# A change to a kernel

A Trainium2 kernel in raw Bass for eight cores. Each change is traced through the code before it is run; then its result is given, and at the end why.

## The inputs

From the reference program:

~~~python
D_MODEL = 1024
BATCH = 2
SEQ = 16384
DEPTH = 1
HEAD_DIM = 128
DIL_PAIRS = ((128, 1), (512, 4), (2048, 16))
A_HEADS_PER_GROUP = 2
A_HEADS = A_HEADS_PER_GROUP * len(DIL_PAIRS)
B_Q_HEADS = 4
B_KV_HEADS = 2
B_WINDOW = 128
M_HEADS = 4
N_MEM = 256
D_FF = 2816
ROPE_THETA = 10000.0
BLOCK = 128
EPS = 1e-6
NEG_INF = -1e30
A_WIDTH = A_HEADS * HEAD_DIM
A_OUT = A_HEADS_PER_GROUP * HEAD_DIM
B_WIDTH = B_Q_HEADS * HEAD_DIM
B_KV_WIDTH = B_KV_HEADS * HEAD_DIM
M_WIDTH = M_HEADS * HEAD_DIM
D_IN = 3 * A_WIDTH + B_WIDTH + 2 * B_KV_WIDTH + M_WIDTH
IN_SPLITS = tuple(np.cumsum([A_WIDTH, A_WIDTH, A_WIDTH, B_WIDTH, B_KV_WIDTH, B_KV_WIDTH]).tolist())
kernel_name = "hybrid_dilated_swa_sink_memory_macaron"
def setup_inputs(seed: int = 0) -> dict:
    key = jax.random.key(seed)
    ks = jax.random.split(key, 24)
    f = jnp.float32
    def w(k, shape, fan_in):
        return jax.random.normal(k, (DEPTH,) + shape, f) * fan_in ** -0.5
    def gain(k):
        return 1.0 + 0.1 * jax.random.normal(k, (DEPTH, D_MODEL), f)
    return {
        "x": jax.random.normal(ks[0], (BATCH, SEQ, D_MODEL), f),
        "mem": jax.random.normal(ks[1], (BATCH, N_MEM, D_MODEL), f),
        "ffn1_norm_pre": gain(ks[2]),
        "ffn1_w_in": w(ks[3], (D_MODEL, 2 * D_FF), D_MODEL),
        "ffn1_w_out": w(ks[4], (D_FF, D_MODEL), D_FF),
        "ffn1_norm_post": gain(ks[5]),
        "mix_norm_pre": gain(ks[6]),
        "w_in": w(ks[7], (D_MODEL, D_IN), D_MODEL),
        "sinks": 0.5 * jax.random.normal(ks[8], (DEPTH, B_Q_HEADS), f),
        "mem_norm": gain(ks[9]),
        "w_mem_kv": w(ks[10], (D_MODEL, 2 * M_WIDTH), D_MODEL),
        "w_gate": w(ks[11], (D_MODEL, 3 * D_MODEL), D_MODEL),
        "b_gate": 0.01 * jax.random.normal(ks[12], (DEPTH, 3 * D_MODEL), f),
        "w_o_a": w(ks[13], (A_OUT, D_MODEL), A_OUT),
        "w_o_b": w(ks[14], (B_WIDTH, D_MODEL), B_WIDTH),
        "w_o_m": w(ks[15], (M_WIDTH, D_MODEL), M_WIDTH),
        "w_out": w(ks[16], (D_MODEL, D_MODEL), D_MODEL),
        "mix_norm_post": gain(ks[17]),
        "ffn2_norm_pre": gain(ks[18]),
        "ffn2_w_in": w(ks[19], (D_MODEL, 2 * D_FF), D_MODEL),
        "ffn2_w_out": w(ks[20], (D_FF, D_MODEL), D_FF),
        "ffn2_norm_post": gain(ks[21]),
    }
~~~

## The kernel

This version passes the check below. Parts that the changes do not touch are left out, as marked.

~~~python
import contextlib
import numpy as np
import concourse.bass as bass
import concourse.mybir as mybir
from concourse.bass_utils import run_bass_kernel_spmd
F32 = mybir.dt.float32
BF16 = mybir.dt.bfloat16
ALU = mybir.AluOpType
AF = mybir.ActivationFunctionType
D = 1024
DFF = 2816
NF = 22
TT = 512
NHALO = 4
NOWN = 8
NTILE = NHALO + NOWN
NTOK = NTILE * TT
# ... lines 18 to 72 left out
def kv_uses(i, full):
    s = [("av0", ("v", i, 1, 3))] if full else []
    s += [("av1", ("v", i, 2, 3))]
    s += [("bv", ("v", i, 3, 3)), ("ak0", ("proj", i, "k1", 1))] if full else []
    s += [("ak1", ("proj", i, "k2", 1))]
    s += [("bk", ("proj", i, "k3", 1))] if full else []
    return s
def piece_uses():
# ... lines 81 to 83 left out
    for i in range(NHALO, NTILE):
        s += kv_uses(i, True)
        s += [("aq0", ("proj", i, "q", 3)), ("aq1", ("proj", i, "q", 5)), ("bq", ("proj", i, "q", 9)), ("mq", ("proj", i, "q", 13))]
        if i + 1 < NTILE:
            s += ffn_uses(1, (i + 1,))
        before = ffn_uses(2, (i - 1,)) if i > NHALO else []
# ... lines 90 to 106 left out
    def tick(self, event, by=1):
        self.now += by
        self.at[event] = self.now
        return self.sem, by
class Queue:
# ... lines 112 to 114 left out
    def wait_ge(self, signal, event):
        if signal.counted is None:
            return
        value = signal.counted[event]
        if self.passed.get(signal, 0) < value:
            self.e.wait_ge(signal.sem, value)
            self.passed[signal] = value
def carve(base, lo, dt, chunks, width=TT):
    size = chunks * width * (4 if dt == F32 else 2)
    ap = base[:, lo // 2:(lo + size) // 2]
    if dt == F32:
        ap = ap.bitcast(F32)
    return ap.rearrange("p (c t) -> p c t", t=width)
class Memory:
    def __init__(self, nc, st):
# ... lines 130 to 137 left out
        self.csd = nc.dram_tensor("cs", [NTILE, 128, 2 * TT], F32, kind="ExternalInput").ap()
# ... lines 139 to 152 left out
        self.masks = sb("masks_sb", [128, NMASK], BF16)
        self.gains = sb("gains_sb", [128, 7, 8], F32)
        self.ghalf = sb("ghalf_sb", [128, 2, 8], F32)
        self.bgate = sb("bgate_sb", [128, 24], F32)
        self.esink = sb("esink_sb", [128, 4], F32)
        self.hb = sb("hb_sb", [128, 1], F32)
        U = [sb("U%d" % k, [128, 8, TT], F32) for k in range(2)]
        self.R = sb("R", [128, 4, TT], F32)
        self.XN = [sb("XN%d" % k, [128, 8, TT], BF16) for k in range(3)]
        self.acc = {k: sb("acc" + k, [128, TT], F32) for k in "ms"}
        self.sq = {k: sb("sq" + k, [128, 2, TT], BF16) for k in "ms"}
        self.rstd = {k: sb("rstd_" + k, [128, TT], F32) for k in "pq"}
        self.mkT = sb("mkT", [128, 4, 256], BF16)
        self.mv = sb("mv", [128, 2, 4, 129], BF16)
        self.rden = sb("rden", [128, 2, 4], F32)
        self.wslot = [sb("wslot%d" % s, [128, SLOT], BF16) for s in range(NSLOT)]
        self.sg = sb("sg", [128, 2, TT], F32)
        self.Pb = sb("Pb", [128, 4, TT], BF16)
        self.ra = sb("ra", [128, 2, TT], F32)
        hid = sb("hid", [128, NF * TT], BF16)
        att = sb("att", [128, 16 * TT], BF16)
        ring = sb("ring", [128, 19466], BF16)
        pair = st.enter_context(nc.psum_tensor("ps67", [128, 2, TT], F32))
        self.ps = [st.enter_context(nc.psum_tensor("ps%d" % k, [128, TT], F32))[:] for k in range(6)] + [pair[:, 0, :], pair[:, 1, :]]
        self.pair = pair[:]
        self.hid = [carve(hid, 0, BF16, NF), carve(ring, 16384, BF16, NF)]
        self.merged, self.th, self.gacc, self.gtmp = [], [], [], []
        for base in (hid, ring):
            self.merged.append(carve(base, 0, BF16, 8))
            self.th.append(carve(base, 8192, F32, 3))
# ... lines 183 to 189 stand in the diff
        self.memn = carve(att, 8192, BF16, 8, 256)
        self.U = [U[0][:], U[1][:], carve(att, 0, F32, 8)]
        self.cst = {"A": self.sg[:], "B": self.Pb[:].rearrange("p c t -> p (c t)").bitcast(F32).rearrange("p (c t) -> p c t", t=TT)}
        self.K, self.V = {}, {}
        for s in range(5):
            self.K[2, s] = carve(ring, 4096 * s, BF16, 2)
            self.V[2, s] = carve(ring, 4096 * s + 2048, BF16, 4, 256)
        for s in range(2):
            self.K[1, s] = carve(ring, 20480 + 4096 * s, BF16, 2)
            self.V[1, s] = carve(ring, 20480 + 4096 * s + 2048, BF16, 4, 256)
        for g, lo in ((0, 28672), (3, 33792)):
            w = VW[g]
            self.K[g, 0] = carve(ring, lo, BF16, 2)
            self.K[g, "p"] = carve(ring, lo + 2048, BF16, 2, 128)
            self.V[g, 0] = carve(ring, lo + 2560, BF16, 4, 2 * w)
            self.V[g, "p"] = carve(ring, lo + 2560 + 16 * w, BF16, 1, 2 * w)
    def piece_f32(self, nm):
        used = self.used[nm]
        return self.wf[128 * self.offs[nm]:128 * (self.offs[nm] + used)].rearrange("(p n) -> p n", n=used)
    def piece_bf16(self, nm):
        return self.wsc[self.pid[nm]][:, 0:self.used[nm]]
VW = {0: 128, 1: 128, 2: 128, 3: 129}
STRIDED = {0: False, 1: True, 2: True, 3: False}
LOOK = 2
LAG = 2
QHEADS = (("aq0", 512, 4, True), ("aq1", 256, 2, True), ("bq", 512, 4, True), ("mq", 512, 4, False))
MAIN = (0, 1, 2, 3, 6, 7)
MAIN_FFN = (0, 1, 2, 3)
AUX = (4, 5)
U_MIX, U_X, U_HALO = 0, 1, 2
# ... lines 220 to 224 left out
def in_blocks(ap):
    return ap.rearrange("p (c n) -> p n c", c=4)
# ... lines 227 to 250 left out
class Walk:
# ... lines 252 to 260 left out
    def next_bank(self):
        b = self.main_pool[self.banks_taken % len(self.main_pool)]
        self.banks_taken += 1
        return b
    def next_aux(self):
        return AUX[self.rotate("aux", 2)[1]]
    def rotate(self, what, n):
        k = self.turn.get(what, 0)
        self.turn[what] = k + 1
        return k, k % n
# ... lines 271 to 277 left out
    def piece_loads(self, upto):
        pass
    def piece_begins(self, k):
        pass
    def cast_background(self):
        pass
# ... lines 284 to 289 left out
    def run_phase(self, main, sides=(), cast=None):
        pace = [[g, rates, 0.0] for g, rates in sides]
        for label in main:
            self.casts_due += (cast or {}).get(label, 0.0)
# ... lines 294 to 301 left out
    def drain(self, g):
        for _ in g:
            pass
    def schedule(self):
# ... lines 306 to 309 left out
        self.run_phase(self.ffn(1, [0, 1], [0, 1], second), [(third, {"in6": 2, "in7": 1, "in8": 1, "in9": 1, "in10": 1, "out": 1})],
                       cast={"out": 0.15})
# ... lines 312 to 316 left out
        self.run_phase(self.ffn(1, [2], [2]), [(post, {"in": 1.6, "out": 1.6})], cast={"in": 0.14, "out": 0.14})
# ... lines 318 to 323 left out
        self.run_phase(self.ffn(1, [3], [0]), [(post, {"in": 1.25, "out": 1.25})], cast={"in": 0.14, "out": 0.14})
# ... lines 325 to 329 left out
        self.run_phase(self.ffn(1, [4], [1]), [(post, {"in": 1.25, "out": 1.25})], cast={"in": 0.14, "out": 0.14})
# ... lines 331 to 340 left out
        for i in range(NHALO, NTILE - 1):
# ... lines 342 to 348 left out
            if own:
                sides.append((mixed, {"in": 0.75, "out": 0.65}))
            self.run_phase(self.ffn(1, [i + 1], [U_X]), sides, cast={"in": 0.15, "out": 0.15} if first else {"in": 0.25, "out": 0.25})
            post = self.post_steps("post1", i + 1, U_X, (i + 1) % 3)
            if own:
                self.drain(mixed)
                self.run_phase(self.ffn(2, [i - 1], [U_MIX]), [(att, {"in": 0.7, "out": 0.6}), (post, {"in": 0.75, "out": 0.65})], cast={"in": 0.2})
# ... lines 356 to 362 left out
            if i + 2 < NTILE:
                pre = self.pre_steps("pre1", i + 2, U_X, (i + 2) % 3)
                if own:
                    self.load_x(i + 2, U_X, "kept")
                    sides.append((pre, {"gate": 0.5, "wout": 1}))
# ... lines 368 to 371 left out
            self.run_phase(self.merge(i), sides, cast={"gate": 0.12, "wout": 0.12})
# ... lines 373 to 401 left out
    def finish(self):
        pass
    def start_loads(self):
        pass
    def const_loads(self):
        pass
    def value_ones(self):
        pass
    def load_x(self, i, u, after):
        pass
    def load_cs(self, i, which):
        pass
    def load_mem(self):
        pass
    def store_y(self, i, u):
        pass
    def save_prev(self, i, g):
        pass
# ... lines 420 to 422 left out
    def ffn_up(self, w, ts, second=None):
        for j in range(11):
            wt = self.next_piece("f%d_in%d" % (w, j))
            for t, i in enumerate(ts):
                if second is not None and t == 1 and j == 0:
                    self.drain(second)
                for half in range(2):
                    f = 2 * j + half
                    bg, bu = self.next_bank(), self.next_bank()
                    self.ffn_in(w, i, t, f, wt, bg, bu, self.rotate("silu", 2)[1])
                    if second is not None and j == 0 and t == 0:
# ... lines 434 to 436 left out
    def ffn_down(self, w, ts, us):
        for o in range(8):
            wt = self.next_piece("f%d_out%d" % (w, o))
            for t, i in enumerate(ts):
                b = self.next_bank()
                yield from self.ffn_out(w, i, t, o, wt, b, us[t])
    def ffn_in(self, w, i, t, f, wt, bg, bu, k):
        pass
# ... lines 445 to 447 left out
    def add_square(self, which, norm, c):
        pass
    def split_sum(self, which, norm):
        pass
    def sum_products(self, which, norm, b, ncols):
        pass
    def stat_fin(self, which, norm, b, ncols):
        pass
    def statistics(self, which, norm, ncols=TT):
# ... lines 457 to 465 left out
    def post_steps(self, norm, i, u, xn):
# ... lines 467 to 470 left out
        for c in range(8):
# ... lines 472 to 474 left out
            if xn is not None:
                self.post_square(norm, i, u, c - 1)
            yield
        if xn is not None:
# ... lines 479 to 484 left out
        after = (NEXT_NORM[norm], i)
# ... lines 486 to 495 left out
    def late_square(self, norm, i, u, c):
        pass
# ... lines 498 to 502 left out
    def residual(self, norm, i, r):
        pass
    def keep(self, norm, i, u):
        pass
    def post_chunk(self, norm, i, u, c):
        pass
    def square_chunk(self, norm, u, c, after, ncols):
        pass
    def pre_steps(self, norm, i, u, xn, ncols=TT):
# ... lines 512 to 517 left out
    def norm_steps(self, norm, i, u, xn, ncols=TT):
# ... lines 519 to 522 left out
    def norm_chunk(self, norm, i, u, xn, c, ncols):
        pass
    def kv_proj(self, i, cst, groups, flush=True):
        full = len(groups) > 1
        if full:
            w = self.next_piece("av0")
            for g in (0, 1):
                yield from self.proj_v(i, w, 512, 256 * g, g)
        w = self.next_piece("av1")
        yield from self.proj_v(i, w, 256, 0, 2)
        if full:
            w = self.next_piece("bv")
            yield from self.proj_v(i, w, 256, 0, 3)
            w = self.next_piece("ak0")
            for hd in range(4):
                g, hh = hd // 2, hd % 2
                self.proj_fm(i, w, 512, hd * 128, cst, self.m.K[g, kslot(g, i)][:, hh, :], ("k%d" % g, hh), STRIDED[g])
                yield "qk"
        w = self.next_piece("ak1")
        for hh in range(2):
            self.proj_fm(i, w, 256, hh * 128, cst, self.m.K[2, kslot(2, i)][:, hh, :], ("k2", hh), True)
            yield "qk"
        if full:
            w = self.next_piece("bk")
            for hh in range(2):
                self.proj_fm(i, w, 256, hh * 128, cst, self.m.K[3, 0][:, hh, :], ("k3", hh), False)
                yield "qk"
        if flush:
            self.rope_flush()
            yield "qk"
    def proj_v(self, i, w, ncols, col0, g):
        for tb in range(4):
            self.proj_v_block(i, w, ncols, col0, g, tb, self.next_bank())
            yield "v"
    rope_waiting = None
# ... lines 558 to 575 stand in the diff
    def project(self, i):
        yield from self.kv_proj(i, "A", (0, 1, 2, 3), flush=False)
        at = 0
        for nm, ncols, nh, rope in QHEADS:
            w = self.next_piece(nm)
            for hd in range(nh):
                self.proj_fm(i, w, ncols, hd * 128, "A" if rope else None, self.m.qT[:, at, :], ("q", at), 2 <= at < 6)
                at += 1
                yield "qk"
    def merge(self, i):
        for o in range(8):
            w = self.next_piece("go%d" % o)
            for br in range(3):
                bg, bp = self.next_bank(), self.next_bank()
                self.gate(i, br, o, w, bg, bp, self.rotate("th", 3)[1], o % 2)
                yield "gate"
        for mm in range(2):
            w = self.next_piece("wout%d" % mm)
            for o4 in range(4):
                self.mix_out(i, 4 * mm + o4, w, self.next_bank())
                yield "wout"
    def gate(self, i, br, o, w, bg, bp, k, k2):
        pass
    def mix_out(self, i, o, w, b):
        pass
    def attention(self, i):
        flat = []
        for name, h, n in attention_groups():
            for u in range(n):
                flat.append((name, h, u, u == 0, u == n - 1))
        staged, late = [], []
        def values():
# ... lines 608 to 614 left out
            if last:
                t = self.rotate("otm", 2)[1] if name in "bm" else None
                self.head_end(i, name, h, t)
                if name in "bm":
                    late.append([LAG, (name, h, t)])
            return last
        for idx, (name, h, u, first, last) in enumerate(flat):
            b = self.next_aux()
            k = self.rotate("P", 4)[1]
# ... lines 624 to 626 left out
            staged.append((name, h, u, first, last, k))
# ... lines 628 to 640 left out
    def score_unit(self, i, name, h, u, b, k):
        pass
    def mask_unit(self, i, name, h, u, first, last, k):
        pass
    def value_unit(self, i, name, h, u, k, first, last):
        pass
    def head_end(self, i, name, h, t):
        pass
    def transposes(self, i, name, h, t, b):
        pass
    def mem_main(self):
        w = self.next_piece("mem0")
        for h in range(4):
            self.mem_key(h, w, self.next_bank())
            yield "mem"
        w = self.next_piece("mem1")
        for tb in range(2):
            self.mem_value(tb, w, self.next_bank())
            yield "mem"
    def mem_key(self, h, w, b):
        pass
    def mem_value(self, tb, w, b):
        pass
class TensorProgram(Walk):
    def __init__(self, queue, mem, sig):
        super().__init__(queue, mem, sig)
        self.emptied = {}
    def piece_begins(self, k):
        self.q.wait_ge((self.s.first if k < NDIRECT else self.s.slot)[k % NSLOT], ("piece", k))
    def bank_empty(self, b):
        if b in self.emptied:
            self.q.wait_ge(*self.emptied[b])
    def sum_products(self, which, norm, b, ncols):
        q, m, s = self.q, self.m, self.s
        self.bank_empty(b)
        q.wait_ge(s.dve, "ones_s")
        q.wait_ge(s.dve, ("split", which, norm))
        q.e.matmul(m.ps[b][:, 0:ncols], lhsT=m.ones_s[:], rhs=m.sq[which][:, 1, 0:ncols], start=True, stop=False)
        q.e.matmul(m.ps[b][:, 0:ncols], lhsT=m.ones_s[:], rhs=m.sq[which][:, 0, 0:ncols], start=False, stop=True) \
            .then_inc(*s.pe.tick(("sum", which, norm)))
        self.emptied[b] = (s.act, ("ln", norm))
    def ffn_in(self, w, i, t, f, wt, bg, bu, k):
        q, m, s = self.q, self.m, self.s
        wg = wt[:, 0:2048].rearrange("p (c n) -> p c n", n=256)
        wu = wt[:, 2048:4096].rearrange("p (c n) -> p c n", n=256)
        half = f % 2
        xn = m.XN[i % 3]
        self.bank_empty(bg)
        for c in range(8):
            q.wait_ge(s.dve, ("xn", "pre%d" % w, i, c))
            ins = q.e.matmul(m.ps[bg], lhsT=wg[:, c, half * 128:(half + 1) * 128], rhs=xn[:, c, :], start=(c == 0), stop=(c == 7))
        ins.then_inc(*s.pe.tick(("gate_up", w, i, f)))
        self.emptied[bg] = (s.dve, ("gated_up", w, i, f))
        self.bank_empty(bu)
        for c in range(8):
            ins = q.e.matmul(m.ps[bu], lhsT=wu[:, c, half * 128:(half + 1) * 128], rhs=xn[:, c, :], start=(c == 0), stop=(c == 7))
        ins.then_inc(*s.pe.tick(("up", w, i, f)))
        self.emptied[bu] = (s.dve, ("hid", w, i, f))
    def ffn_out(self, w, i, t, o, wt, b, u):
        q, m, s = self.q, self.m, self.s
        wo = wt[:, 0:NF * 128].rearrange("p (c n) -> p c n", n=128)
        self.bank_empty(b)
        for f in range(NF):
            q.wait_ge(s.dve, ("hid", w, i, f))
            ins = q.e.matmul(m.ps[b], lhsT=wo[:, f, :], rhs=m.hid[t][:, f, :], start=(f == 0), stop=(f == NF - 1))
            if f == 10:
                yield "out"
# ... lines 708 to 722 stand in the diff
        self.bank_empty(b)
        for c in range(8):
            q.wait_ge(s.dve, ("xn", "mix", i, c))
            x = m.XN[i % 3][:, c, :]
            x = x.rearrange("p (n c) -> p c n", c=4)[:, tb] if STRIDED[g] else block(x, tb)
            ins = q.e.matmul(m.ps[b][:, 0:256], lhsT=x, rhs=wv[:, c, col0:col0 + 256], start=(c == 0), stop=(c == 7))
        ins.then_inc(*s.pe.tick(("v", i, g, tb)))
        self.emptied[b] = (s.act if tb % 2 == 0 else s.dve, ("value", i, g, tb))
    def score_unit(self, i, name, h, u, b, k):
        q, m, s = self.q, self.m, self.s
        g, row = unit_of(name, u)
        at = q_at(name, h, g)
        self.bank_empty(b)
        if g == "m":
            q.wait_ge(s.act, ("cast", i, "q", at))
            q.wait_ge(s.act, ("mkT", 3))
            ins = q.e.matmul(m.ps[b], lhsT=m.mkT[:, h, 128 * u:128 * (u + 1)], rhs=m.qT[:, at, :], start=True, stop=True)
        else:
            slots, blocks, _, _ = band_rows(i, g)[row]
            kvh = h // 2 if g == 3 else h
            q.wait_ge(s.pool, ("roped", i, "q", at))
            q.wait_ge(s.pool, ("roped", i, "k%d" % g, kvh))
            if "p" in slots:
                q.wait_ge(s.dve, ("prev", i - 1, g))
            for a in range(4):
                kT = m.K[g, slots[a]][:, kvh, :]
                kT = kT if slots[a] == "p" else block(kT, blocks[a])
                ins = q.e.matmul(block(m.ps[b], a), lhsT=kT, rhs=block(m.qT[:, at, :], a), start=(a == 0), stop=(a == 3))
        ins.then_inc(*s.pe.tick(("score", i, name, h, u)))
        self.emptied[b] = (s.act, ("P", i, name, h, u))
    def value_unit(self, i, name, h, u, k, first, last):
# ... lines 754 to 756 left out
        if first:
            self.bank_empty(nb)
            self.bank_empty(db)
# ... lines 760 to 780 left out
        if last:
            if name == "a12":
                self.emptied[nb], self.emptied[db] = (s.act, ("ra", i, h, 0)), (s.act, ("ra", i, h, 1))
            elif name == "a0":
                self.emptied[nb], self.emptied[db] = (s.dve, ("numerator", i, h)), (s.dve, ("denominator", i, h))
            else:
                self.emptied[nb] = self.emptied[db] = (s.dve, ("otm", i, name, h))
    def transposes(self, i, name, h, t, b):
        q, m, s = self.q, self.m, self.s
        self.bank_empty(b)
# ... lines 791 to 795 left out
        self.emptied[b] = (s.act, ("oT", i, name, h))
    def gate(self, i, br, o, w, bg, bp, k, k2):
# ... lines 798 to 801 left out
        self.bank_empty(bg)
# ... lines 803 to 805 left out
        self.emptied[bg] = (s.act, ("tanh", i, o, br))
        self.bank_empty(bp)
        for kc in range(nk):
            q.wait_ge(s.dve if br == 0 else s.act, ("oT", i, name, kc))
            ins = q.e.matmul(m.ps[bp], lhsT=wo[:, kc, :], rhs=m.qT[:, o_at(name, kc), :], start=(kc == 0), stop=(kc == nk - 1))
        ins.then_inc(*s.pe.tick(("branch", i, o, br)))
        self.emptied[bp] = (s.dve, ("gated", i, o, br))
    def mix_out(self, i, o, w, b):
        q, m, s = self.q, self.m, self.s
        wv = w[:, 0:4096].rearrange("p (c n) -> p c n", n=512)
        self.bank_empty(b)
        for c in range(8):
            q.wait_ge(s.dve, ("merged", i, c))
            ins = q.e.matmul(m.ps[b], lhsT=wv[:, c, (o % 4) * 128:(o % 4 + 1) * 128], rhs=m.merged[is_last(i)][:, c, :], start=(c == 0), stop=(c == 7))
        ins.then_inc(*s.pe.tick(("wout", i, o)))
        self.emptied[b] = (s.act, ("mixed", i, o))
    def mem_key(self, h, w, b):
        q, m, s = self.q, self.m, self.s
        wv = w[:, 0:4096].rearrange("p (c n) -> p c n", n=512)
        self.bank_empty(b)
        for c in range(8):
            q.wait_ge(s.dve, ("xn", "mem", 0, c))
            ins = q.e.matmul(m.ps[b][:, 0:256], lhsT=wv[:, c, h * 128:(h + 1) * 128], rhs=m.memn[:, c, :], start=(c == 0), stop=(c == 7))
        ins.then_inc(*s.pe.tick(("mk", h)))
        self.emptied[b] = (s.act, ("mkT", h))
    def mem_value(self, tb, w, b):
        q, m, s = self.q, self.m, self.s
        wv = w[:, 0:4096].rearrange("p (c n) -> p c n", n=512)
        self.bank_empty(b)
        for c in range(8):
            ins = q.e.matmul(m.ps[b], lhsT=m.memn[:, c, tb * 128:(tb + 1) * 128], rhs=wv[:, c, :], start=(c == 0), stop=(c == 7))
        ins.then_inc(*s.pe.tick(("mv", tb)))
        self.emptied[b] = (s.dve, ("mv", tb))
class ScalarProgram(Walk):
# ... lines 840 to 846 stand in the diff
        if c == 0:
            if before is not None:
                q.wait_ge(s.dve, ("split", which, before))
            out = m.acc[which][:, 0:ncols]
        else:
            if c <= 2:
                if before is not None:
                    q.wait_ge(s.pe, ("sum", which, before))
            else:
                q.wait_ge(s.dve, ("added", which, norm, c - 2))
            out = m.sq[which][:, (c - 1) % 2, 0:ncols]
        if c == 7:
            self.norms[which] = norm
        q.e.activation(out=out, in_=src, func=AF.Square, scale=scale).then_inc(*s.act.tick(("square", which, norm, c)))
    scaled = {"p": None, "q": None}
    def stat_fin(self, which, norm, b, ncols):
        q, m, s = self.q, self.m, self.s
        r = "p" if which == "m" else "q"
        q.wait_ge(s.pe, ("sum", which, norm))
        if self.scaled[r] is not None:
            q.wait_ge(s.dve, self.scaled[r])
        self.scaled = {**self.scaled, r: ("xn" if r == "q" else "x", *norm, 7)}
        rstd = m.rstd[r][:, 0:ncols]
        q.e.activation(out=rstd, in_=m.ps[b][:, 0:ncols], func=AF.Ln, bias=EPS, scale=1.0).then_inc(*s.act.tick(("ln", norm)))
        q.wait_ge(s.act, ("ln", norm))
        q.e.activation(out=rstd, in_=rstd, func=AF.Exp, scale=-0.5).then_inc(*s.act.tick(("rstd", norm)))
    def square_chunk(self, norm, u, c, after, ncols):
        q, m, s = self.q, self.m, self.s
        if after is not None:
            q.wait_ge(s.dve, after)
# ... lines 877 to 880 left out
        src = m.memx[:, c, :] if norm[0] == "mem" else m.U[u][:, c, :]
        self.square("s", norm, c, src, ncols)
    def late_square(self, norm, i, u, c):
        q, m, s = self.q, self.m, self.s
        q.wait_ge(s.act, ("F", 1, i, c))
        self.square("m", (norm, i), c, m.U[u][:, c, :])
    def ffn_in(self, w, i, t, f, wt, bg, bu, k):
        q, m, s = self.q, self.m, self.s
        n = len(self.tanhs)
        q.wait_ge(s.pe, ("gate_up", w, i, f))
        if n >= 2:
            q.wait_ge(s.dve, ("hid", *self.tanhs[n - 2]))
        if w == 1 and f == 0:
            self.rotated_free(i)
        elif w == 2 and i == NTILE - 2 and f == 0:
            self.rotated_free(NTILE)
        self.tanhs.append((w, i, f))
        q.e.activation(out=m.sg[:, k, :], in_=m.ps[bg], func=AF.Tanh, scale=0.5).then_inc(*s.act.tick(("tanh", w, i, f)))
    def rotated_free(self, i):
        if i == 3:
            self.q.wait_ge(self.s.dve, ("rope_sin", 0, "k2", 1))
        elif i > 4:
            self.q.wait_ge(self.s.dve, ("rope_sin", i - 1, "q", 9))
    def ffn_out(self, w, i, t, o, wt, b, u):
        q, m, s = self.q, self.m, self.s
        yield "out"
        q.wait_ge(s.pe, ("down", w, i, o))
        if t == 0:
            self.square("m", ("post%d" % w, i), o, m.ps[b])
        if w == 2:
# ... lines 911 to 928 stand in the diff
            return
        q.wait_ge(s.pe, ("v", i, g, tb))
        if g in (0, 3) and i > 3:
            q.wait_ge(s.dve, ("prev", i - 1, g))
        if g == 3 and i == 3:
            q.wait_ge(s.dve, "value_ones")
        out, src = m.V[g, kslot(g, i)][:, tb, :], m.ps[b][:, 0:256]
        if VW[g] != 128:
            out = out.rearrange("p (h d) -> p h d", h=2)[:, :, 0:128]
            src = src.rearrange("p (h d) -> p h d", h=2)
        q.e.copy(out=out, in_=src).then_inc(*s.act.tick(("value", i, g, tb)))
    def score_unit(self, i, name, h, u, b, k):
        q, m, s = self.q, self.m, self.s
        g, row = unit_of(name, u)
        n = len(self.units)
        q.wait_ge(s.pe, ("score", i, name, h, u))
        if n >= 4:
            q.wait_ge(s.pe, ("pv", *self.units[n - 4]))
        self.units.append((i, name, h, u))
        halo = (False,) * 4 if g == "m" else band_rows(i, g)[row][3]
        n_halo = 128 * sum(halo)
        if n_halo:
            ins = q.e.activation(out=m.Pb[:, k, 0:n_halo], in_=m.ps[b][:, 0:n_halo], func=AF.Exp, bias=m.hb[:, 0:1], scale=SCALE)
        if n_halo < TT:
            ins = q.e.activation(out=m.Pb[:, k, n_halo:TT], in_=m.ps[b][:, n_halo:TT], func=AF.Exp, scale=SCALE)
        ins.then_inc(*s.act.tick(("P", i, name, h, u)))
    def head_end(self, i, name, h, t):
        q, m, s = self.q, self.m, self.s
        if name != "a12":
            return
# ... lines 959 to 961 left out
        for k in range(2):
            q.e.copy(out=m.ra[:, k, :].rearrange("p (n c) -> p c n", c=4), in_=m.ps[6 + k].rearrange("p (c n) -> p c n", c=4)) \
                .then_inc(*s.act.tick(("ra", i, h, k)))
    def transposes(self, i, name, h, t, b):
        q, m, s = self.q, self.m, self.s
        q.wait_ge(s.pe, ("turned", i, name, h))
        q.e.copy(out=m.qT[:, o_at(name, h), :], in_=m.ps[b]).then_inc(*s.act.tick(("oT", i, name, h)))
    def gate(self, i, br, o, w, bg, bp, k, k2):
        q, m, s = self.q, self.m, self.s
        n = len(self.gates)
        q.wait_ge(s.pe, ("gate", i, o, br))
        if n >= 3:
            q.wait_ge(s.dve, ("gated", *self.gates[n - 3]))
        self.gates.append((i, o, br))
# ... lines 976 to 991 left out
    def mem_key(self, h, w, b):
        q, m, s = self.q, self.m, self.s
        q.wait_ge(s.pe, ("mk", h))
        q.e.copy(out=m.mkT[:, h, :], in_=m.ps[b][:, 0:256]).then_inc(*s.act.tick(("mkT", h)))
# ... lines 996 to 1000 left out
class VectorProgram(Walk):
# ... lines 1002 to 1008 left out
    def const_loads(self):
        q, m, s = self.q, self.m, self.s
        q.wait_ge(s.const["gains"], "landed")
        q.e.tensor_scalar(out=m.ghalf[:, 0, :], in0=m.gains[:, 1, :], scalar1=0.5, scalar2=None, op0=ALU.mult)
        q.e.tensor_scalar(out=m.ghalf[:, 1, :], in0=m.gains[:, 5, :], scalar1=0.5, scalar2=None, op0=ALU.mult).then_inc(*s.dve.tick("ghalf"))
        q.wait_ge(s.const["bgate"], "landed")
        q.e.tensor_scalar(out=m.bgate[:], in0=m.bgate[:], scalar1=0.5, scalar2=None, op0=ALU.mult).then_inc(*s.dve.tick("bhalf"))
# ... lines 1016 to 1039 left out
    def post_chunk(self, norm, i, u, c):
# ... lines 1041 to 1046 left out
        q.e.scalar_tensor_tensor(out=f, in0=f, scalar=gain[:, c:c + 1], in1=m.rstd["p"][:], op0=ALU.mult, op1=ALU.mult) \
            .then_inc(*s.dve.tick(("scaled", norm, i, c)))
        q.wait_ge(s.dve, ("scaled", norm, i, c))
        slot = self.rotate("residual", 4)[1] // 2
        q.wait_ge(s.r[slot], (norm, i, c // 2))
        q.e.tensor_tensor(out=f, in0=f, in1=m.R[:, 2 * slot + c % 2, :], op=ALU.add).then_inc(*s.dve.tick(("x", norm, i, c)))
    def norm_chunk(self, norm, i, u, xn, c, ncols):
# ... lines 1054 to 1056 left out
        q.wait_ge(s.act, ("rstd", (norm, i)))
        q.wait_ge(s.const["gains"], "landed")
        if c == 0:
            self.xn_free(norm, i)
        if norm in ("mix", "pre2"):
            q.wait_ge(s.dve, ("x", "post1" if norm == "mix" else "postmix", i, c))
        q.e.scalar_tensor_tensor(out=out[:, c, :], in0=src[:, c, :], scalar=m.gains[:, gi, c:c + 1],
                                 in1=m.rstd["q"][:, 0:ncols], op0=ALU.mult, op1=ALU.mult).then_inc(*s.dve.tick(("xn", norm, i, c)))
    def xn_free(self, norm, i):
        q, s = self.q, self.s
        if norm == "mix":
            q.wait_ge(s.pe, ("up", 1, i, 21))
        elif norm == "pre2":
            q.wait_ge(s.pe, ("branch", i, 7, 2))
        elif norm == "pre1" and i >= 3:
            q.wait_ge(s.pe, ("proj", i - 3, "k3" if i == 6 else "k2", 1) if i < 7 else ("up", 2, i - 3, 21))
    def ffn_in(self, w, i, t, f, wt, bg, bu, k):
        q, m, s = self.q, self.m, self.s
        if w == 1 and i >= 3 and f == 4:
            q.wait_ge(s.pool, ("roped", i - 2, "k2", 1) if i < 5 else ("roped", i - 1, "q", 9))
        elif w == 2 and i == NTILE - 2 and f == 4:
            q.wait_ge(s.pool, ("roped", i + 1, "q", 9))
        q.wait_ge(s.act, ("tanh", w, i, f))
        q.e.scalar_tensor_tensor(out=m.sg[:, k, :], in0=m.sg[:, k, :], scalar=1.0, in1=m.ps[bg], op0=ALU.add, op1=ALU.mult) \
            .then_inc(*s.dve.tick(("gated_up", w, i, f)))
        q.wait_ge(s.dve, ("gated_up", w, i, f))
        q.wait_ge(s.pe, ("up", w, i, f))
        q.e.scalar_tensor_tensor(out=m.hid[t][:, f, :], in0=m.sg[:, k, :], scalar=0.5, in1=m.ps[bu], op0=ALU.mult, op1=ALU.mult) \
            .then_inc(*s.dve.tick(("hid", w, i, f)))
    def ffn_out(self, w, i, t, o, wt, b, u):
        yield "out"
# ... lines 1088 to 1094 stand in the diff
        q.wait_ge(s.act, ("cast", i, *head))
        q.wait_ge(s.cs[cst], ("cs", i))
        if n >= 3:
            q.wait_ge(s.pool, ("roped", *self.ropes[n - 3]))
# ... lines 1099 to 1105 stand in the diff
            return
        q.wait_ge(s.pe, ("v", i, g, tb))
        if g in (0, 3) and i > 3:
            q.wait_ge(s.dve, ("prev", i - 1, g))
        out, src = m.V[g, kslot(g, i)][:, tb, :], m.ps[b][:, 0:256]
        if VW[g] != 128:
            out = out.rearrange("p (h d) -> p h d", h=2)[:, :, 0:128]
            src = src.rearrange("p (h d) -> p h d", h=2)
        q.e.tensor_copy(out=out, in_=src).then_inc(*s.dve.tick(("value", i, g, tb)))
    def save_prev(self, i, g):
        q, m, s = self.q, self.m, self.s
        if i >= NHALO:
            q.wait_ge(s.pe, ("pv", i, "m", 3, 1))
        q.wait_ge(s.pool, ("roped", i, "k%d" % g, 1))
        q.wait_ge(s.dve, ("value", i, g, 3))
        q.e.tensor_copy(out=m.K[g, "p"][:], in_=m.K[g, 0][:, :, 384:512])
        q.e.tensor_copy(out=m.V[g, "p"][:, 0, :], in_=m.V[g, 0][:, 3, :]).then_inc(*s.dve.tick(("prev", i, g)))
    def mask_unit(self, i, name, h, u, first, last, k):
        q, m, s = self.q, self.m, self.s
        g, row = unit_of(name, u)
        if g == "m":
            return
        mo = band_rows(i, g)[row][2]
        q.wait_ge(s.const["masks"], "landed")
        q.wait_ge(s.act, ("P", i, name, h, u))
        p = m.Pb[:, k, :].rearrange("p (a n) -> p a n", a=4)
        q.e.tensor_tensor(out=p, in0=p, in1=m.masks[:, mo:mo + 128].unsqueeze(1).to_broadcast([128, 4, 128]), op=ALU.min) \
            .then_inc(*s.dve.tick(("masked", i, name, h, u)))
    def head_end(self, i, name, h, t):
        q, m, s = self.q, self.m, self.s
# ... lines 1136 to 1138 left out
        if name == "a0":
# ... lines 1140 to 1148 left out
            q.e.tensor_tensor(out=m.qT[:, o_at(name, h), :], in0=m.ra[:, 0, :], in1=den, op=ALU.mult).then_inc(*s.dve.tick(("oT", i, "a0", h)))
# ... lines 1150 to 1154 left out
        self.otms.append((i, name, h))
# ... lines 1156 to 1165 left out
        q.e.tensor_tensor(out=m.otm[:, t, :].rearrange("p (k b d) -> p k b d", k=2, b=2), in0=v[:, :, :, 0:128],
                          in1=r.unsqueeze(3).to_broadcast([128, 2, 2, 128]), op=ALU.mult).then_inc(*s.dve.tick(("otm", i, name, h)))
    def gate(self, i, br, o, w, bg, bp, k, k2):
# ... lines 1169 to 1173 left out
        if br == 0:
            if o >= 2:
                q.wait_ge(s.dve, ("merged", i, o - 2))
            q.e.scalar_tensor_tensor(out=acc, in0=m.th[is_last(i)][:, k, :], scalar=1.0, in1=m.ps[bp], op0=ALU.add, op1=ALU.mult).then_inc(*s.dve.tick(("gated", i, o, 0)))
# ... lines 1178 to 1180 left out
        q.e.scalar_tensor_tensor(out=tmp, in0=m.th[is_last(i)][:, k, :], scalar=1.0, in1=m.ps[bp], op0=ALU.add, op1=ALU.mult).then_inc(*s.dve.tick(("gated", i, o, br)))
# ... lines 1182 to 1193 left out
class PoolProgram(Walk):
    def __init__(self, queue, mem, sig):
# ... lines 1196 to 1199 left out
        self.cast = 0
# ... lines 1201 to 1206 left out
        self.q.wait_ge(self.s.x[1][1], ("x", 1))
    def piece_loads(self, upto):
        q, m, s = self.q, self.m, self.s
        while self.pieces_begun <= min(upto, NDIRECT - 1):
            k = self.pieces_begun
            nm = self.pieces[k][0]
            if k >= NSLOT:
                q.wait_ge(s.pe, self.pieces[k - NSLOT][1])
                q.wait_ge(s.back[k % NSLOT], ("back", k - NSLOT))
            q.e.dma_start(out=m.wslot[k % NSLOT][:, 0:m.used[nm]], in_=m.piece_f32(nm)).then_inc(*s.first[k % NSLOT].tick(("piece", k), 16))
            self.pieces_begun += 1
    def const_loads(self):
        q, m, s = self.q, self.m, self.s
        q.wait_ge(s.pe, self.pace)
        q.e.dma_start(out=m.masks[:], in_=m.masksd).then_inc(*s.const["masks"].tick("landed", 16))
        q.e.dma_start(out=m.rperm[:], in_=m.rpermd).then_inc(*s.const["rperm"].tick("landed", 16))
    def cast_background(self):
        q, m, s = self.q, self.m, self.s
        k = self.cast
        if k >= len(self.background):
            return
        nm = self.background[k]
        if k >= 2:
            q.wait_ge(s.cast[k % 2], self.background[k - 2])
        q.wait_ge(s.pe, self.pace)
        q.e.dma_start(out=m.piece_bf16(nm), in_=m.piece_f32(nm)).then_inc(*s.cast[k % 2].tick(nm, 16))
        self.cast += 1
    def ffn_in(self, w, i, t, f, wt, bg, bu, k):
        self.pace = ("up", w, i, f)
    def ffn_out(self, w, i, t, o, wt, b, u):
# ... lines 1237 to 1249 stand in the diff
        t0, t1 = m.rt[:, 2 * k3, :], m.rt[:, 2 * k3 + 1, :]
        if len(dst.shape) == 3:
            t0, t1 = t0.rearrange("p (n c) -> p n c", c=4), t1.rearrange("p (n c) -> p n c", c=4)
        q.e.tensor_tensor(out=dst, in0=t0, in1=t1, op=ALU.add).then_inc(*s.pool.tick(("roped", i, *head)))
def cast_order(pieces):
    direct = [nm for nm, _ in pieces[:NDIRECT]]
    return list(dict.fromkeys(nm for nm, _ in pieces if nm not in direct))
class SyncProgram(Walk):
    def __init__(self, queue, mem, sig):
        super().__init__(queue, mem, sig)
        self.pieces_begun = NDIRECT
        self.cast_turn = {nm: k % 2 for k, nm in enumerate(cast_order(self.pieces))}
        self.residuals = []
    def start_loads(self):
        q, m, s = self.q, self.m, self.s
        self.load_x(0, 0, None)
        q.e.dma_start(out=m.gains[:], in_=m.gainsd).then_inc(*s.const["gains"].tick("landed", 16))
        self.load_x(1, 1, None)
        q.e.dma_start(out=m.esink[:], in_=m.sinksd.partition_broadcast(128)).then_inc(*s.const["esink"].tick("landed", 16))
        q.e.dma_start(out=m.bgate[:], in_=m.bgated).then_inc(*s.const["bgate"].tick("landed", 16))
        q.e.dma_start(out=m.hb[:], in_=m.hbd).then_inc(*s.const["hb"].tick("landed", 16))
    def load_x(self, i, u, after):
        q, m, s = self.q, self.m, self.s
        for h in range(2):
            if after == "kept":
                q.wait_ge(s.dve, ("xn", "mix", i - 1, 7))
                q.wait_ge(s.kept["post1"][h], i - 1)
            elif after is not None:
                q.wait_ge(s.dve, after)
            q.e.dma_start(out=m.U[u][:, 4 * h:4 * h + 4, :].rearrange("p c t -> p (c t)"), in_=m.xT[i][:, 2048 * h:2048 * h + 2048]) \
                .then_inc(*s.x[u][h].tick(("x", i), 16))
    def residual(self, norm, i, r):
# ... lines 1282 to 1286 left out
        self.residuals.append((norm, i, r))
# ... lines 1288 to 1300 left out
    def load_cs(self, i, which):
        q, m, s = self.q, self.m, self.s
        if i == 0:
            q.wait_ge(s.dve, ("hid", 1, 2, 21))
        elif i in (2, 3):
            q.wait_ge(s.dve, ("rope_sin", i - 1, "k2", 1))
        elif i == 4:
            q.wait_ge(s.dve, ("hid", 1, 4, 21))
        elif i > 4:
            q.wait_ge(s.dve, ("hid", 2, i - 2, 21) if i > 5 else ("hid", 1, 5, 21))
        q.e.dma_start(out=m.cst[which].rearrange("p c t -> p (c t)"), in_=m.csd[i]).then_inc(*s.cs[which].tick(("cs", i), 16))
# ... lines 1312 to 1327 left out
    def piece_loads(self, upto):
        q, m, s = self.q, self.m, self.s
        while self.pieces_begun <= min(upto, len(self.pieces) - 1):
# ... lines 1331 to 1335 left out
            if nm in self.cast_turn:
                q.wait_ge(s.cast[self.cast_turn[nm]], nm)
# ... lines 1338 to 1345 left out
class Signals:
    def __init__(self, nc, st, counted):
        self.every = []
        def signal(name):
            sig = Signal(st.enter_context(nc.semaphore(name)), None if counted is None else counted[len(self.every)])
            self.every.append(sig)
# ... lines 1352 to 1362 left out
        self.cs = {k: signal("cs%s_landed" % k) for k in "AB"}
# ... lines 1364 to 1366 left out
        self.cast = [signal("weights_cast%d" % k) for k in range(2)]
# ... lines 1368 to 1406 left out
def flat_weights(w):
    ptab = piece_table()
    out = []
    for nm, parts in ptab.items():
# ... lines 1411 to 1415 left out
        out.append(img.reshape(-1))
    return np.concatenate(out)
_CACHE = {}
def make_in_maps(inputs):
# ... lines 1420 to 1430 left out
    for c in range(8):
# ... lines 1432 to 1443 left out
        cs = np.empty((128, 2, NTOK), np.float32)
        cs[0:64, 0] = cos
        cs[64:128, 0] = cos
        cs[0:64, 1] = -sin
        cs[64:128, 1] = sin
# ... lines 1449 to 1451 left out
        cs = np.ascontiguousarray(cs.reshape(128, 2, NTILE, TT).transpose(2, 0, 1, 3)).reshape(NTILE, 128, 2 * TT)
        mt = np.ascontiguousarray(mem[b].T.reshape(8, 128, 256).transpose(1, 0, 2)).reshape(128, 8 * 256)
        m.update(xT=xt, cs=cs, hb=hbv, memT=mt, masks=masks, rperm=rp, gains=gains,
                 bgate=bg, sinks=sinks)
        in_maps.append(m)
# ... lines 1457 to 1469 left out
~~~

## The check

Each version is built for the chip and then run in the instruction-level simulator with its race detector on. The run must end, and the outputs must be finite and agree with the reference within bounds. A version can fail by a data race, a semaphore race, a deadlock, NaN or inf, wrong values, a read of memory that it has not written, or a refusal by the build. The simulator fills memory that was never written with NaN and refuses most reads of bytes that still belong to an earlier tile.

## Change 1, to the kernel above

~~~diff
--- before.py
+++ after.py
@@ -183,7 +183,6 @@
             self.gacc.append(carve(base, 14336, F32, 2))
             self.gtmp.append(carve(base, 18432, F32, 2))
         self.rt = carve(hid, 4096, F32, 6)
-        self.xb = carve(hid, 16384, F32, 2)
         self.qT = carve(att, 0, BF16, 14)
         self.otm = carve(att, 14336, BF16, 2)
         self.memx = carve(att, 0, F32, 8, 256)
@@ -558,18 +557,18 @@
     def proj_fm(self, i, w, ncols, col0, cst, dst, head, strided):
         rope = cst is not None
         b = self.next_bank()
-        k = self.rotate("rope", 2)[1] if rope else None
-        self.proj_head(i, w, ncols, col0, b, k, dst, head)
+        b2 = self.next_bank() if rope else None
+        self.proj_head(i, w, ncols, col0, b, b2, dst, head)
         self.rope_flush()
         if rope:
-            self.rope_waiting = (i, b, k, in_blocks(dst) if strided else dst, cst, head)
+            self.rope_waiting = (i, b, b2, in_blocks(dst) if strided else dst, cst, head)
     def rope_flush(self):
         if self.rope_waiting is not None:
             held, self.rope_waiting = self.rope_waiting, None
             self.rope_head(*held)
-    def proj_head(self, i, w, ncols, col0, b, k, dst, head):
-        pass
-    def rope_head(self, i, b, k, dst, cst, head):
+    def proj_head(self, i, w, ncols, col0, b, b2, dst, head):
+        pass
+    def rope_head(self, i, b, b2, dst, cst, head):
         pass
     def proj_v_block(self, i, w, ncols, col0, g, tb, b):
         pass
@@ -708,15 +707,20 @@
         ins.then_inc(*s.pe.tick(("down", w, i, o)))
         self.emptied[b] = (s.act, ("F", w, i, o))
         yield "out"
-    def proj_head(self, i, w, ncols, col0, b, k, dst, head):
+    def proj_head(self, i, w, ncols, col0, b, b2, dst, head):
         q, m, s = self.q, self.m, self.s
         wv = w[:, 0:8 * ncols].rearrange("p (c n) -> p c n", n=ncols)
         self.bank_empty(b)
+        if b2 is not None:
+            self.bank_empty(b2)
         for c in range(8):
             q.wait_ge(s.dve, ("xn", "mix", i, c))
             ins = q.e.matmul(m.ps[b], lhsT=wv[:, c, col0:col0 + 128], rhs=m.XN[i % 3][:, c, :], start=(c == 0), stop=(c == 7))
         ins.then_inc(*s.pe.tick(("proj", i, *head)))
-        self.emptied[b] = (s.act, ("cast", i, *head)) if k is None else (s.dve, ("rope_cos", i, *head))
+        if b2 is None:
+            self.emptied[b] = (s.act, ("cast", i, *head))
+        else:
+            self.emptied[b], self.emptied[b2] = (s.dve, ("rope_cos", i, *head)), (s.dve, ("rope_sin", i, *head))
     def proj_v_block(self, i, w, ncols, col0, g, tb, b):
         q, m, s = self.q, self.m, self.s
         wv = w[:, 0:8 * ncols].rearrange("p (c n) -> p c n", n=ncols)
@@ -840,7 +844,7 @@
     def __init__(self, queue, mem, sig):
         super().__init__(queue, mem, sig)
         self.norms = {"m": None, "s": None}
-        self.tanhs, self.gates, self.casts, self.units = [], [], [], []
+        self.tanhs, self.gates, self.units = [], [], []
     def square(self, which, norm, c, src, ncols=TT, scale=1.0):
         q, m, s = self.q, self.m, self.s
         before = self.norms[which]
@@ -911,18 +915,14 @@
             q.wait_ge(s.kept["postmix"][o // 4], i)
         q.e.copy(out=m.U[u][:, o, :], in_=m.ps[b]).then_inc(*s.act.tick(("F", w, i, o)))
         yield "out"
-    def proj_head(self, i, w, ncols, col0, b, k, dst, head):
+    def proj_head(self, i, w, ncols, col0, b, b2, dst, head):
         q, m, s = self.q, self.m, self.s
         q.wait_ge(s.pe, ("proj", i, *head))
-        if k is None:
+        if b2 is None:
             q.e.copy(out=dst, in_=m.ps[b]).then_inc(*s.act.tick(("cast", i, *head)))
             return
-        n = len(self.casts)
-        if n >= 2:
-            q.wait_ge(s.dve, ("rope_sin", *self.casts[n - 2]))
-        self.casts.append((i, *head))
-        q.e.copy(out=m.xb[0:64, k, :], in_=m.ps[b][64:128, :])
-        q.e.copy(out=m.xb[64:128, k, :], in_=m.ps[b][0:64, :]).then_inc(*s.act.tick(("cast", i, *head)))
+        q.e.copy(out=m.ps[b2][0:64, :], in_=m.ps[b][64:128, :])
+        q.e.copy(out=m.ps[b2][64:128, :], in_=m.ps[b][0:64, :]).then_inc(*s.act.tick(("cast", i, *head)))
     def proj_v_block(self, i, w, ncols, col0, g, tb, b):
         q, m, s = self.q, self.m, self.s
         if tb % 2:
@@ -1088,7 +1088,7 @@
         if o > 0 and t == 0:
             self.add_square("m", ("post%d" % w, i), o - 1)
         yield "out"
-    def rope_head(self, i, b, k, dst, cst, head):
+    def rope_head(self, i, b, b2, dst, cst, head):
         q, m, s = self.q, self.m, self.s
         cs = m.cst[cst]
         n = len(self.ropes)
@@ -1099,7 +1099,7 @@
         self.ropes.append((i, *head))
         k3 = n % 3
         q.e.tensor_tensor(out=m.rt[:, 2 * k3, :], in0=m.ps[b], in1=cs[:, 0, :], op=ALU.mult).then_inc(*s.dve.tick(("rope_cos", i, *head)))
-        q.e.tensor_tensor(out=m.rt[:, 2 * k3 + 1, :], in0=m.xb[:, k, :], in1=cs[:, 1, :], op=ALU.mult).then_inc(*s.dve.tick(("rope_sin", i, *head)))
+        q.e.tensor_tensor(out=m.rt[:, 2 * k3 + 1, :], in0=m.ps[b2], in1=cs[:, 1, :], op=ALU.mult).then_inc(*s.dve.tick(("rope_sin", i, *head)))
     def proj_v_block(self, i, w, ncols, col0, g, tb, b):
         q, m, s = self.q, self.m, self.s
         if tb % 2 == 0:
@@ -1237,13 +1237,13 @@
         yield "out"
         self.pace = ("down", w, i, o)
         yield "out"
-    def proj_head(self, i, w, ncols, col0, b, k, dst, head):
+    def proj_head(self, i, w, ncols, col0, b, b2, dst, head):
         self.pace = ("proj", i, *head)
     def gate(self, i, br, o, w, bg, bp, k, k2):
         self.pace = ("branch", i, o, br)
     def mix_out(self, i, o, w, b):
         self.pace = ("wout", i, o)
-    def rope_head(self, i, b, k, dst, cst, head):
+    def rope_head(self, i, b, b2, dst, cst, head):
         q, m, s = self.q, self.m, self.s
         q.wait_ge(s.dve, ("rope_sin", i, *head))
         k3 = self.rotate("rt", 3)[1]
~~~

### Trace

1. Hunks in order.
 - Memory: `self.xb` (hid bytes 16384 to 20480, two F32 chunks) goes.
 - `proj_fm`: the two-way "rope" rotation goes, and a rotated head takes a second main bank `b2`; `rope_waiting` carries it.
 - Tensor `proj_head`: waits for both banks, records `emptied` for both.
 - Scalar `__init__`: `casts` goes.
 - Scalar `proj_head`: the wait on `("rope_sin", *self.casts[n - 2])` goes; the half-swapped copies land in `m.ps[b2]`.
 - Vector `rope_head`: the sine product reads `m.ps[b2]`, not `xb`.
 - Pool: signatures only.

2. Legality of the new operands. The Scalar copies read `m.ps[b][64:128, :]` and write `m.ps[b2][0:64, :]`, then the opposite halves. `m.ps` tensors are F32, 512 columns, one 2 KiB bank each (6 and 7 are the two halves of `pair`). The Trainium skill's PSUM page lets ScalarE read and write PSUM, writes needing a 4-byte dtype; F32 meets that. The 64-to-0 partition move was already made by the old copies into `xb`. The sine product has `in0=m.ps[b2]` and `in1=cs[:, 1, :]`, and cst is a view of `sg` or `Pb`, both SBUF. That page warns that a second PSUM tensor input on VectorE reads as zeros; here there is only one. The output `rt` is SBUF F32. Legal.

3. Who writes b2 before it is read? The two copies cover partitions 0 to 63 and 64 to 127, all 512 columns. The second increments `("cast", i, *head)`; the first precedes it on a strict FIFO engine. Vector has `q.wait_ge(s.act, ("cast", i, *head))` before both products, so b2 is full. Values equal the old `xb`, which was F32 too.

4. Is b2 free when Scalar writes it, now that the casts wait is gone? Tensor does `self.bank_empty(b2)` before the eight matmuls into b, the last of which increments `("proj", i, *head)`. Scalar waits on that event first. Thus the last reader of b2 finishes, then Tensor passes its wait, then proj, then the copy. The removed wait protected only the two `xb` chunks; the chain through Tensor replaces it. Closed by `self.bank_empty(b2)`.

5. Is b2 protected afterwards? `self.emptied[b2]` becomes `(s.dve, ("rope_sin", i, *head))`, the increment of the product that reads b2. `emptied[b]` is `rope_cos`, which follows the cast wait, so Scalar's reads of b are over as well. The printed bank users (ffn_in, ffn_out, proj_v_block, mix_out, mem_key, score_unit and the rest) call `bank_empty` before writing. A later matmul into b2 opens with start=True, so the data Scalar left there is not accumulated. The Trainium skill says ScalarE writes do not alter the written bits, and start clears them over the bank.

6. Bank rotation by hand with six banks (0,1,2,3,6,7), starting at 0: head 0 gets 0,1; head 1 gets 2,3; head 2 gets 6,7; head 3 gets 0,1 and waits for head 0's cos and sin. Head 0's `rope_head` is walked inside head 1's `proj_fm`, well before head 3. With an odd start, head 0 gets 1,2, head 1 gets 3,6, head 2 gets 7,0, head 3 gets 1,2: still two distinct banks each. With the four-bank pool, head 2 reuses head 0's pair and head 0's flush came in head 1. Within one head b and b2 are consecutive calls, never equal.

7. Could Tensor wait on something that stands behind Tensor? Suppose some interleaved step takes one bank between head n and n+1 in a four-bank pool, so that n+1's b2 is head n's b. Tensor then waits for `rope_cos` of n before proj n+1. Vector's `rope_head(n)` needs cast n, cs and `roped` of n-3. Cast n precedes head n+1 on Scalar, and Vector prints no work of its own for `proj_head`. Nothing in `rope_head(n)` needs proj n+1, so no cycle results. Whether such interleaving occurs sits in left-out schedule lines, but it would only delay.

8. End trips. `kv_proj` with flush calls `rope_flush` after the last key head, so its emptied events get their ticks. In `project`, the last rope head is bq's fourth (at=9); mq's first head has cst None, so b2 is None, takes one bank, and its `rope_flush` issues head 9's rope. The remaining three mq heads find nothing waiting. No event is recorded without being ticked.

9. Bank conflicts. While Scalar copies head n between its b and b2, Vector may read head n-1's banks, which differ because Tensor could not have reused them for head n without `rope_cos` and `rope_sin` of n-1. Tensor may write head n+1's b, both of that head's banks emptied first. Vector touches head n's pair only after cast n. V blocks take separate banks through the same dictionary. Banks 6 and 7, used by value units for numerators and denominators, pass `bank_empty(nb)` and `bank_empty(db)`. No simultaneous same-bank access follows.

10. Did another Scalar access live off the removed `rope_sin` wait? Candidates are writes into `sg` and `Pb` (the cst buffers). For `sg`, `rotated_free` waits explicitly on `rope_sin` of tile 0 or i-1. For `Pb`, `score_unit` on Tensor waits on Pool `("roped", i, "q", at)`, which follows that head's `rope_sin` on in-order Vector, later than the halo tiles' sines; Scalar waits on `score`. The gate's `th` overlaps `rt` in hid bytes, but the gates' projections follow attention on its roped keys and queries; gate lines are partly left out. `passed` skips only waits already made, so dropping one merely lets a later wait be emitted. Closed.

11. Does the removed name survive? The printed `xb` uses were the declaration, two copies and one product, all changed. Freed bytes 16384 to 20480 of hid still serve `gacc`, `gtmp` and ffn hidden chunks, with one writer fewer. `rt` at 4096 to 16384 keeps its Pool wait for three heads back and the ffn `f == 4` roped waits. The first `rt` write in a tile still follows cast, hence proj, hence earlier Tensor reads of hid.

12. Semaphore counts. The act tick for cast and the dve ticks for cos and sin are unchanged in number and order, each semaphore incremented by its own engine. No new semaphore appears, and waits remain at-least tests of counted values.

13. Weighing. No fault has been found. The riskiest access is Scalar's write of `m.ps[b2]` with no wait of its own on the bank's earlier reader; `self.bank_empty(b2)` ahead of the proj matmuls, together with Scalar's wait on proj, orders it. The residue is in left-out schedule lines. Forecast: the version passes.

Verdict before the run: it passes the check (chance of passing: 90 in 100).

### Result

The version passed the check.

## Why change 1 passed

A near version failed with a data race:

~~~text
PsumBankConflict: PSUM bank conflict (core 0): DVE READ(ps67) and the earlier Activation READ(ps67) both use PSUM bank 0, partitions 0-31, and nothing orders them: the earlier instruction is Activation instruction #179 and engine DVE is only synchronized with Activation instructions through #177.
Prior Instruction I-21940 : ACT TensorCopy out=[dt.float32@ps67_set+66048:[[1024, 64], [1, 512]]] in=[dt.float32@ps67_set:[[1024, 64], [1, 512]]]  update:S[activations_done]++1
[cut]
~~~

From that version to this one:

~~~diff
--- before.py
+++ after.py
@@ -1093,5 +1093,5 @@
         cs = m.cst[cst]
         n = len(self.ropes)
-        q.wait_ge(s.pe, ("proj", i, *head))
+        q.wait_ge(s.act, ("cast", i, *head))
         q.wait_ge(s.cs[cst], ("cs", i))
         if n >= 3:
@@ -1100,5 +1100,4 @@
         k3 = n % 3
         q.e.tensor_tensor(out=m.rt[:, 2 * k3, :], in0=m.ps[b], in1=cs[:, 0, :], op=ALU.mult).then_inc(*s.dve.tick(("rope_cos", i, *head)))
-        q.wait_ge(s.act, ("cast", i, *head))
         q.e.tensor_tensor(out=m.rt[:, 2 * k3 + 1, :], in0=m.ps[b2], in1=cs[:, 1, :], op=ALU.mult).then_inc(*s.dve.tick(("rope_sin", i, *head)))
     def proj_v_block(self, i, w, ncols, col0, g, tb, b):
~~~

The place where it could most easily have broken is the pair of banks that Scalar and Vector now share. Scalar's two copies read `m.ps[b]` and write `m.ps[b2]`; Vector's cosine product reads `m.ps[b]` and its sine product reads `m.ps[b2]`. What keeps them apart is `q.wait_ge(s.act, ("cast", i, *head))` standing before both products: the second copy increments that event.

The near version waited on `("proj", i, *head)` instead of the cast before the cosine product, and took the cast wait after it. Its message names a DVE READ of ps67 against an earlier Activation READ of bank 0. The prior instruction is a TensorCopy of 64 partitions by 512 columns between the two halves of `pair`, from partitions 0 to 63 of the first to partitions 64 to 127 of the second (66048 is 64 x 1024 + 512): the second half-swap copy, with b = 6 and b2 = 7 as indices of `m.ps`; the message's bank 0 is the bank of `m.ps[6]`. The reading instruction is cut from the message, but the code leaves only the cosine product of the same head: earlier Vector reads of that bank are waited for by Tensor before the proj matmuls, and the sine product and all later Vector work stand behind the cast wait. Both only read, yet the message reports a conflict. The rule also stands in the Trainium skill's PSUM page: two engines on one bank and quadrant collide, reads against reads included.

Reuse of b2 is closed by `self.bank_empty(b2)` ahead of the proj matmuls and by Scalar's wait on proj.

The trace in hindsight. Step 9 decided it, with "Vector touches head n's pair only after cast n"; the near version shows what happens when that order is missing. Step 4 closes the removed casts wait correctly, and step 2 correctly finds one PSUM input in the sine product. Step 7 rested on left-out schedule lines, and step 10 partly on left-out gate lines; the pass settles both doubts for the simulator. A chip run: not run.

To carry over. When a staging buffer moves from SBUF into a PSUM bank, check that every other engine's later access to both banks, reads included, waits for the copying engine's last increment, and that the bank's earlier reader is waited for before the copy.
